# A change to a kernel

A Trainium2 kernel in Tile. Each change is traced through the code before it is run; then its result is given, and at the end why.

## The inputs

From the reference program:

~~~python
D_MODEL = 2048
BATCH = 1
SEQ = 512
DEPTH = 2
HEAD_DIM = 128
N_HEADS_NA = 6
N_HEADS_DIL = 6
N_HEADS_MEM = 4
W_NA = N_HEADS_NA * HEAD_DIM
W_DIL = N_HEADS_DIL * HEAD_DIM
W_MEM = N_HEADS_MEM * HEAD_DIM
MIX_WIDTH = W_NA + W_DIL + W_MEM
IN_SPLITS = (W_NA,) * 4 + (W_DIL,) * 4 + (W_MEM,) * 2
IN_COLS = sum(IN_SPLITS)
N_MEM = 256
GRID_W = 64
NA_WIN_ROWS = 8
NA_WIN_COLS = 16
NA_QCOL_BLOCK = 16
NA_KCOL_BLOCK = 32
DIL_CONFIGS = ((128, 1), (512, 4), (2048, 16))
ROPE_THETA = 10000.0
EPS = 1e-6
NEG = -1e30
SCALE = HEAD_DIM ** -0.5
kernel_name = "hybrid_natten_dilated_memory_encoder"
_drawn_inputs = setup_inputs
def setup_inputs(seed: int = 0) -> dict:
    key = jax.random.key(seed)
    ks = jax.random.split(key, 10)
    f32 = jnp.float32
    x = jax.random.normal(ks[0], (BATCH, SEQ, D_MODEL), f32)
    mem = jax.random.normal(ks[1], (BATCH, N_MEM, D_MODEL), f32)
    norm_g = 1.0 + 0.02 * jax.random.normal(ks[2], (DEPTH, D_MODEL), f32)
    w_in = jax.random.normal(ks[3], (DEPTH, D_MODEL, IN_COLS), f32) * D_MODEL ** -0.5
    na_rpb = 0.02 * jax.random.normal(ks[4], (DEPTH, N_HEADS_NA, 2 * NA_WIN_ROWS - 1, 2 * NA_WIN_COLS - 1), f32)
    mem_norm_g = 1.0 + 0.02 * jax.random.normal(ks[5], (D_MODEL,), f32)
    w_mem_kv = jax.random.normal(ks[6], (DEPTH, D_MODEL, 2 * W_MEM), f32) * D_MODEL ** -0.5
    w_out = jax.random.normal(ks[7], (DEPTH, MIX_WIDTH, D_MODEL), f32) * MIX_WIDTH ** -0.5
    final_g = 1.0 + 0.02 * jax.random.normal(ks[8], (D_MODEL,), f32)
    return {"x": x, "mem": mem, "norm_g": norm_g, "w_in": w_in, "na_rpb": na_rpb,
            "mem_norm_g": mem_norm_g, "w_mem_kv": w_mem_kv, "w_out": w_out, "final_g": final_g}
def setup_inputs(seed=0):
    import zlib
    import numpy as np
    out = dict(_drawn_inputs(seed))
    spreads = {}
    factors = {'norm_g': 8.0, 'na_rpb': 8.0, 'mem_norm_g': 8.0, 'final_g': 2.864}
    for name, (base, spread) in spreads.items():
        noise = np.random.default_rng([zlib.crc32(name.encode()), seed]).standard_normal(out[name].shape)
        drawn = base * np.exp(spread * noise) if base else spread * noise
        out[name] = __import__('jax').numpy.asarray(drawn.astype(out[name].dtype))
    for name, factor in factors.items():
        out[name] = (out[name] * factor).astype(out[name].dtype)
    return out
~~~

## The kernel

This version passes the check below.

~~~python
import math
from contextlib import ExitStack
import concourse.bass as bass
import concourse.tile as tile
from concourse import mybir
from concourse.masks import make_identity
from concourse._compat import with_exitstack
F32 = mybir.dt.float32
F32R = mybir.dt.float32r
I32 = mybir.dt.int32
BF16 = mybir.dt.bfloat16
AF = mybir.ActivationFunctionType
ALU = mybir.AluOpType
AX = mybir.AxisListType
PSUM = bass.MemoryType.PSUM
DRAM = bass.MemoryType.DRAM
P = 128
T = 512
D = 2048
KO = D // P
NL = 2
H_NA, H_DL, H_M = 6, 6, 4
NMEM = 256
SCALE = P ** -0.5
EPS = 1e-6
NEG = -1e30
W_HALF = 1024
AHEAD = 3
W_BUFS = 4
U_BUFS = 62
LAST = 2
NA_TIMES = (5.0, 1.3, 2.5)
DIL_TIMES = (7.0, 1.3, 3.0)
MEM_TIMES = (4.0, 0.7, 3.0)
FIRST_LOADS = (1, 3, 2, 2, 2, 2, 2, 2)
SEQ = (
    [("v", 0)]
    + [(s, h) for h in range(2) for s in ("naq", "nak")]
    + [("mk", h) for h in range(H_M)]
    + [("mv", 0)]
    + [("mq", h) for h in range(H_M)]
    + [(s, h) for h in range(2, 4) for s in ("naq", "nak")]
    + [("v", 1)]
    + [(s, h) for h in range(4, 6) for s in ("naq", "nak")]
    + [(s, h) for h in range(2) for s in ("dlq", "dlk")]
    + [("v", 2)]
    + [(s, h) for h in range(2, 6) for s in ("dlq", "dlk")]
    + [("g", j) for j in range(16)]
    + [("o", j) for j in range(16)]
)
MIX = [("m", h) for h in range(H_M)] + [("na", h) for h in range(H_NA)] + [("dl", h) for h in range(H_DL)]
NA_KB = [(0, 2), (0, 3), (1, 4), (2, 4)]
NA_OFF = [384, 0, 0, 640]
@with_exitstack
def hybrid_kernel(ctx: ExitStack, tc: tile.TileContext, xT, memT, gains, rpbw, wts, cs_tab, dil_tab, na_tab, outT):
    nc = tc.nc
    cpool = ctx.enter_context(tc.tile_pool(name="cpool", bufs=1))
    sb = ctx.enter_context(tc.tile_pool(name="sb", bufs=2))
    ps = ctx.enter_context(tc.tile_pool(name="ps", bufs=1, space=PSUM))
    dpool = ctx.enter_context(tc.tile_pool(name="dpool", bufs=1, space=DRAM))
    uid = [0]
    def nm(s):
        uid[0] += 1
        return f"{s}_{uid[0]}"
    def f32t(tag, bufs, n=T):
        return sb.tile([P, n], F32, tag=tag, bufs=bufs, name=nm(tag))
    def f32rt(tag, bufs, n=T):
        return sb.tile([P, n], F32R, tag=tag, bufs=bufs, name=nm(tag))
    def u32():
        return f32t("u", U_BUFS)
    def u32r():
        return f32rt("u", U_BUFS)
    def tmp(n=T):
        return sb.tile([P, T], F32, tag="tmp", bufs=4, name=nm("tmp"))[:, :n]
    def acc_bank():
        return ps.tile([P, T], F32, tag="acc", bufs=4, name=nm("acc"))
    def sc_bank():
        return ps.tile([P, T], F32, tag="sc", bufs=3, name=nm("sc"))
    def stat():
        return sb.tile([P, 1], F32, tag="stat", bufs=24, name=nm("stat"))
    ident = cpool.tile([P, P], F32, tag="ident", name="ident")
    make_identity(nc, ident)
    ones = cpool.tile([P, P], F32, tag="ones", name="ones")
    nc.gpsimd.memset(ones, 1.0)
    g_sb = cpool.tile([P, 4 * KO], F32, tag="g_sb", name="g_sb")
    nc.sync.dma_start(out=g_sb, in_=gains)
    dil_sb = cpool.tile([P, 7 * P], F32, tag="dil_sb", name="dil_sb")
    namask = cpool.tile([P, 7 * P], F32, tag="namask", name="namask")
    rope_c = cpool.tile([P, T], F32, tag="rope_c", name="rope_c")
    rope_s = cpool.tile([P, T], F32, tag="rope_s", name="rope_s")
    rstd = cpool.tile([P, T], F32, tag="rstd", name="rstd")
    rstd_tok = cpool.tile([P, 4], F32, tag="rstd_tok", name="rstd_tok")
    rstd_m = cpool.tile([P, NMEM], F32, tag="rstd_m", name="rstd_m")
    rstd_mtok = cpool.tile([P, 2], F32, tag="rstd_mtok", name="rstd_mtok")
    ssq = cpool.tile([P, T], F32, tag="ssq", name="ssq")
    xs = dpool.tile([KO, P, T], F32, tag="xs", name="xs")
    stream = []
    for layer in range(NL):
        at = 0
        for key in SEQ:
            tiles = 4 if key[0] in ("v", "mv") else 1
            if layer + 1 < NL or key not in [("o", j) for j in range(KO - LAST, KO)]:
                stream += [(layer, key, at + i // 2, i % 2) for i in range(2 * tiles)]
            at += tiles
    ready = []
    used = [0]
    first_loads = []
    def load_half(layer, at, half, pieces=1):
        raw, hi, lo = f32t("wr", W_BUFS, W_HALF), f32rt("wh", W_BUFS, W_HALF), f32rt("wl", W_BUFS, W_HALF)
        n = W_HALF // pieces
        for c in range(0, W_HALF, n):
            nc.sync.dma_start(out=raw[:, c:c + n], in_=wts[layer, at, :, half * W_HALF + c:half * W_HALF + c + n])
            split(raw[:, c:c + n], hi[:, c:c + n], lo[:, c:c + n])
        return hi, lo
    def next_half(layer, key):
        n = used[0]
        assert stream[n][:2] == (layer, key)
        while len(ready) < min(n + 1 + AHEAD, len(stream)):
            m = len(ready)
            if m < len(FIRST_LOADS):
                for _ in range(FIRST_LOADS[m]):
                    first_loads.pop(0)()
            ready.append(load_half(stream[m][0], stream[m][2], stream[m][3], 2 if m == 0 else 1))
        used[0] += 1
        w, ready[n] = ready[n], None
        return w
    def split(x, hi, lo):
        nc.scalar.copy(hi, x)
        nc.vector.tensor_tensor(lo, x, hi.bitcast(F32), ALU.subtract)
        return hi, lo
    def split_scaled(x, g, hi, lo):
        nc.scalar.activation(hi, x, AF.Copy, scale=g)
        nc.vector.scalar_tensor_tensor(lo, x, g, hi.bitcast(F32), ALU.mult, ALU.subtract)
        return hi, lo
    clock = [0.0]
    steps = []
    def pump():
        while steps and steps[0][0] <= clock[0]:
            steps.pop(0)[1]()
    def flush():
        while steps:
            steps.pop(0)[1]()
    def mm3(out, a, b, start, stop):
        nc.tensor.matmul(out, lhsT=a[0], rhs=b[0], start=start, stop=False)
        nc.tensor.matmul(out, lhsT=a[0], rhs=b[1], start=False, stop=False)
        nc.tensor.matmul(out, lhsT=a[1], rhs=b[0], start=False, stop=stop)
        clock[0] += 3 * out.shape[-1] / 2400.0
    def gemm_t(l, key, act, n=T):
        acc = acc_bank()
        for half in range(2):
            hi, lo = next_half(l, key)
            for k8 in range(8):
                ko = half * 8 + k8
                sl = slice(k8 * P, (k8 + 1) * P)
                mm3(acc[:, :n], (hi[:, sl], lo[:, sl]), act[ko], ko == 0, ko == KO - 1)
                pump()
        return acc
    def gemm_v(l, key, act, ntok, hook=None):
        accs = [acc_bank() for _ in range(ntok)]
        for q in range(8):
            hi, lo = next_half(l, key)
            if hook is not None:
                hook(q)
            for t in range(ntok):
                ts = slice(t * P, (t + 1) * P)
                for kk in range(2):
                    ko = 2 * q + kk
                    sl = slice(kk * 512, (kk + 1) * 512)
                    mm3(accs[t], (act[ko][0][:, ts], act[ko][1][:, ts]), (hi[:, sl], lo[:, sl]),
                        ko == 0, ko == KO - 1)
                    pump()
        return accs
    def add_square(src, first, n=T, acc=None):
        acc = ssq if acc is None else acc
        if first:
            nc.scalar.activation(acc[:, :n], src, AF.Square)
        else:
            sq = tmp(n)
            nc.scalar.activation(sq, src, AF.Square)
            nc.vector.tensor_tensor(acc[:, :n], acc[:, :n], sq, ALU.add)
    def rsqrt(out, src_ps, n):
        a = sb.tile([P, 4], F32, tag="rs", bufs=4, name=nm("rs"))[:, :n]
        nc.vector.tensor_scalar(a, src_ps, 1.0 / D, EPS, ALU.mult, ALU.add)
        u = sb.tile([P, 4], F32, tag="rs", bufs=4, name=nm("rs"))[:, :n]
        nc.vector.tensor_single_scalar(u.bitcast(I32), a.bitcast(I32), 1, op=ALU.logical_shift_right)
        nc.vector.tensor_scalar(out.bitcast(I32), u.bitcast(I32), -1.0, 1597463007.0, ALU.mult, ALU.add)
        for _ in range(3):
            nc.vector.tensor_tensor(u, out, out, ALU.mult)
            nc.vector.scalar_tensor_tensor(u, u, -0.5, a, ALU.mult, ALU.mult)
            nc.vector.scalar_tensor_tensor(out, u, 1.5, out, ALU.add, ALU.mult)
    def rms_scales(bc, tok, n, *accs):
        nt = n // P
        pt = sc_bank()
        for t in range(nt):
            for i, acc in enumerate(accs):
                nc.tensor.matmul(pt[:, t:t + 1], lhsT=acc[:, t * P:(t + 1) * P], rhs=ones[:, 0:1],
                                 start=i == 0, stop=i == len(accs) - 1)
        rsqrt(tok, pt[:, :nt], nt)
        pb = sc_bank()
        for t in range(nt):
            dg = sb.tile([P, P], F32, tag="dg", bufs=2, name=nm("dg"))
            nc.vector.tensor_scalar(dg, ident, tok[:, t:t + 1], None, ALU.mult)
            nc.tensor.matmul(pb[:, t * P:(t + 1) * P], lhsT=ones, rhs=dg, start=True, stop=True)
        if bc is not None:
            nc.scalar.copy(bc, pb[:, :n])
        return pb
    def attend(q, score, v, order, first, gap, wait):
        out = u32()
        probs, pts, bank = {}, {}, []
        def scores(qt):
            probs[qt] = score(qt)
        def transposes(n):
            tr = sc_bank()
            qs = order[n][1]
            w = len(qs) * P
            for i, (qt, col) in enumerate(qs):
                nc.tensor.transpose(tr[:, i * P:(i + 1) * P], probs[qt][:, col:col + P], ident)
            clock[0] += len(qs) * 0.107
            pts[n] = split(tr[:, :w], f32rt("pth", 2)[:, :w], f32rt("ptl", 2)[:, :w])
        def values(n):
            kt, qs = order[n]
            if n == 0:
                bank.append(ps.tile([P, T], F32, tag="pv", bufs=1, name=nm("pv")))
            c0 = qs[0][0] * P
            mm3(bank[0][:, c0:c0 + len(qs) * P], v[kt], pts.pop(n), n == 0, n == len(order) - 1)
            if n == len(order) - 1:
                nc.scalar.copy(out, bank[0])
        at = clock[0] + first
        for qt in range(4):
            steps.append((at, lambda qt=qt: scores(qt)))
            at += gap
        at += wait
        for n in range(len(order) + 1):
            if n < len(order):
                steps.append((at, lambda n=n: transposes(n)))
            if n > 0:
                steps.append((at, lambda n=n - 1: values(n)))
            at += 2 * gap
        steps.sort(key=lambda s: s[0])
        return out
    def softmax(s, w, neg_max, scale, src):
        l = stat()
        nc.scalar.activation(s[:, :w], src, AF.Exp, bias=neg_max, scale=scale, accum_out=l)
        r = stat()
        nc.vector.reciprocal(r, l)
        nc.vector.tensor_scalar(s[:, :w], s[:, :w], r, None, ALU.mult)
        return s
    def biased_scores(q, k, qt, k0, k1, bias):
        w = k1 - k0
        sc = sc_bank()
        qs = slice(qt * P, (qt + 1) * P)
        mm3(sc[:, :w], (q[0][:, qs], q[1][:, qs]), (k[0][:, k0:k1], k[1][:, k0:k1]), True, True)
        s = f32t("p", 4)
        neg_max = stat()
        nc.vector.tensor_tensor_reduce(out=s[:, :w], in0=sc[:, :w], in1=bias, scale=-1.0, scalar=3e38,
                                       op0=ALU.add, op1=ALU.min, accum_out=neg_max)
        return softmax(s, w, neg_max, -1.0, s[:, :w])
    def na_head(l, h, q, k, v):
        e = sb.tile([P, 384], F32, tag="e", bufs=2, name=nm("e"))
        nc.sync.dma_start(out=e, in_=rpbw[l, h])
        nab = sb.tile([P, 7 * P], F32, tag="nab", bufs=1, name=nm("nab"))
        ev = e.rearrange("p (r u c) -> p u r c", r=8, u=3)
        def score(cb):
            if cb == 0:
                for off, b0, nb in ((0, 0, 3), (384, 1, 2), (640, 0, 2)):
                    o = nab[:, off:off + nb * P].rearrange("p (u r c) -> p u r c", u=nb, r=8)
                    m = namask[:, off:off + nb * P].rearrange("p (u r c) -> p u r c", u=nb, r=8)
                    nc.gpsimd.tensor_tensor(o, ev[:, b0:b0 + nb], m, ALU.add)
            k0, k1 = NA_KB[cb]
            w = (k1 - k0) * P
            return biased_scores(q, k, cb, k0 * P, k1 * P, nab[:, NA_OFF[cb]:NA_OFF[cb] + w])
        order = []
        for kt in (0, 3, 1, 2):
            order.append((kt, [(cb, (kt - NA_KB[cb][0]) * P) for cb in range(4) if NA_KB[cb][0] <= kt < NA_KB[cb][1]]))
        return attend(q, score, v, order, *NA_TIMES)
    def dil_head(q, k, v):
        def score(qt):
            return biased_scores(q, k, qt, 0, T, dil_sb[:, (3 - qt) * P:(7 - qt) * P])
        return attend(q, score, v, [(kt, [(qt, kt * P) for qt in range(4)]) for kt in range(4)], *DIL_TIMES)
    def mem_head(q, mk, v):
        def score(qt):
            sc = sc_bank()
            qs = slice(qt * P, (qt + 1) * P)
            mm3(sc[:, :NMEM], (q[0][:, qs], q[1][:, qs]), mk, True, True)
            neg_max = stat()
            nc.vector.tensor_reduce(neg_max, sc[:, :NMEM], AX.X, ALU.max, negate=True)
            return softmax(f32t("p", 4), NMEM, neg_max, 1.0, sc[:, :NMEM])
        return attend(q, score, v, [(kt, [(qt, kt * P) for qt in range(4)]) for kt in range(2)], *MEM_TIMES)
    def act_tile(l, ko, x):
        return split_scaled(x, g_sb[:, l * KO + ko:l * KO + ko + 1], u32r(), u32r())
    xraw = []
    def load_x():
        x = f32t("p", 4)
        nc.sync.dma_start(out=x, in_=xT[len(xraw)])
        xraw.append(x)
    first_loads += [load_x] * KO
    act = []
    for l in range(NL):
        mem = []
        macc = sb.tile([P, NMEM], F32, tag="e", bufs=2, name=nm("macc")) if l == 0 else None
        def memory_tile():
            raw = u32()
            k2 = len(mem) // 2
            nc.sync.dma_start(out=raw.rearrange("p (k n) -> p k n", k=2),
                              in_=memT[2 * k2:2 * k2 + 2].rearrange("k p n -> p k n"))
            hi, lo = u32r(), u32r()
            for i in range(2):
                ko, c = 2 * k2 + i, slice(i * NMEM, (i + 1) * NMEM)
                mem.append(split_scaled(raw[:, c], g_sb[:, 2 * KO + ko:2 * KO + ko + 1], hi[:, c], lo[:, c]))
                if l == 0:
                    add_square(raw[:, c], ko == 0, NMEM, macc)
        def beside_first(q):
            if l == 0:
                for ko in range(len(act), min(2 * q + 4, KO)):
                    x = xraw[ko]
                    act.append(act_tile(0, ko, x))
                    add_square(x, ko == 0)
            if q == (6 if l == 0 else 1):
                rms_scales(rstd, rstd_tok, T, ssq)
        def qk_tile(key, scale):
            acc = gemm_t(l, key, act)
            t = u32()
            nc.vector.scalar_tensor_tensor(t, acc, scale, rstd, ALU.mult, ALU.mult)
            return split(t, u32r(), u32r())
        def rope_tile(key, scale):
            acc = gemm_t(l, key, act)
            t, u = u32(), tmp()
            nc.vector.scalar_tensor_tensor(t, acc, scale, rope_c, ALU.mult, ALU.mult)
            nc.vector.scalar_tensor_tensor(u[64:], acc[:64], scale, rope_s[:64], ALU.mult, ALU.mult)
            nc.vector.scalar_tensor_tensor(u[:64], acc[64:], scale, rope_s[64:], ALU.mult, ALU.mult)
            nc.vector.tensor_tensor(t, t, u, ALU.add)
            return split(t, u32r(), u32r())
        def v_split(accs, scales):
            out = []
            for t, acc in enumerate(accs):
                out.append(split_scaled(acc, scales[:, t:t + 1], u32r(), u32r()))
            return out
        def head_v(v, i):
            return [(hi[:, i * P:(i + 1) * P], lo[:, i * P:(i + 1) * P]) for hi, lo in v]
        def memory_heads():
            if l == 0:
                rms_scales(rstd_m, rstd_mtok, NMEM, macc)
            mk = []
            for h in range(H_M):
                if h % 2 == 0:
                    hi, lo = u32r(), u32r()
                t = tmp(NMEM)
                c = slice((h % 2) * NMEM, (h % 2 + 1) * NMEM)
                acc = gemm_t(l, ("mk", h), mem, NMEM)
                nc.vector.tensor_tensor(t, acc[:, :NMEM], rstd_m, ALU.mult)
                mk.append(split(t, hi[:, c], lo[:, c]))
            mv = v_split(gemm_v(l, ("mv", 0), mem, 2), rstd_mtok)
            for h in range(H_M):
                o["m", h] = mem_head(qk_tile(("mq", h), SCALE), mk[h], head_v(mv, h))
        o = {}
        for n in range(H_NA + H_DL):
            if n % 4 == 0:
                v = v_split(gemm_v(l, ("v", n // 4), act, 4, beside_first if n == 0 else None), rstd_tok)
                if n == 0:
                    if l == 0:
                        nc.sync.dma_start(out=namask, in_=na_tab)
                        nc.sync.dma_start(out=dil_sb, in_=dil_tab)
                    nc.sync.dma_start(out=rope_c, in_=cs_tab[0])
                    nc.sync.dma_start(out=rope_s, in_=cs_tab[1])
                    nc.gpsimd.tensor_tensor(rope_c, rope_c, rstd, ALU.mult)
                    nc.gpsimd.tensor_tensor(rope_s, rope_s, rstd, ALU.mult)
            if n == 2:
                memory_heads()
            if n < H_NA:
                q = qk_tile(("naq", n), SCALE)
                k = qk_tile(("nak", n), 1.0)
                for _ in range(4 if n < 2 else 0):
                    memory_tile()
                o["na", n] = na_head(l, n, q, k, head_v(v, n % 4))
            else:
                q = rope_tile(("dlq", n - H_NA), SCALE)
                k = rope_tile(("dlk", n - H_NA), 1.0)
                o["dl", n - H_NA] = dil_head(q, k, head_v(v, n % 4))
        mix = []
        for j, head in enumerate(MIX):
            acc = gemm_t(l, ("g", j), act)
            z, e = tmp(), tmp()
            nc.vector.tensor_tensor(z, acc, rstd, ALU.mult)
            nc.scalar.activation(e, z, AF.Exp, scale=-1.0)
            nc.vector.tensor_scalar(e, e, 1.0, None, ALU.add)
            nc.vector.reciprocal(e, e)
            y = o[head]
            nc.vector.tensor_tensor(y, y, z, ALU.mult)
            nc.vector.tensor_tensor(y, y, e, ALU.mult)
            mix.append(split(y, u32r(), u32r()))
        assert not steps
        act = []
        out = []
        for j in range(KO if l + 1 < NL else KO - LAST):
            old = f32t("p", 4)
            nc.sync.dma_start(out=old, in_=xT[j] if l == 0 else xs[j])
            acc = gemm_t(l, ("o", j), mix)
            x = u32()
            nc.vector.tensor_tensor(x, acc, old, ALU.add)
            add_square(x, j == 0)
            if l + 1 < NL:
                nc.sync.dma_start(out=xs[j], in_=x)
                act.append(act_tile(l + 1, j, x))
            else:
                nc.scalar.activation(x, x, AF.Copy, scale=g_sb[:, 3 * KO + j:3 * KO + j + 1])
                out.append(x)
    cols = range(KO - LAST, KO)
    olds, ws = [], []
    for j in cols:
        old = f32t("p", 4)
        nc.sync.dma_start(out=old, in_=xs[j])
        olds.append(old)
        ws.append([])
        for c in range(4):
            raw = u32()
            nc.sync.dma_start(out=raw, in_=wts[NL - 1, 80 - KO + j, :, c * T:(c + 1) * T])
            ws[-1].append(split(raw, u32r(), u32r()))
        out.append(u32())
    n = T // 2
    spans = [slice(0, n), slice(n, T)]
    squares = [[ssq[:, ts]] for ts in spans]
    def project(half, i):
        ts, j = spans[half], cols[i]
        acc = acc_bank()
        for ko in range(KO):
            w, sl = ws[i][ko // 4], slice(ko % 4 * P, (ko % 4 + 1) * P)
            mm3(acc[:, :n], (w[0][:, sl], w[1][:, sl]), (mix[ko][0][:, ts], mix[ko][1][:, ts]), ko == 0, ko == KO - 1)
        x = out[j][:, ts]
        nc.vector.tensor_tensor(x, acc[:, :n], olds[i][:, ts], ALU.add)
        sq = tmp(n)
        nc.scalar.activation(sq, x, AF.Square)
        squares[half].append(sq)
        nc.scalar.activation(x, x, AF.Copy, scale=g_sb[:, 3 * KO + j:3 * KO + j + 1])
    def scales(half):
        return rms_scales(None, rstd_tok[:, 2 * half:2 * half + 2], n, *squares[half])
    def finish(half, bc):
        ts = spans[half]
        for j, x in enumerate(out):
            nc.vector.tensor_tensor(x[:, ts], x[:, ts], bc[:, :n], ALU.mult)
            queue = nc.sync if j % 2 == 0 else nc.scalar
            queue.dma_start(out=outT[j][:, ts], in_=x[:, ts])
    project(0, 0)
    project(0, 1)
    project(1, 0)
    bc = scales(0)
    project(1, 1)
    finish(0, bc)
    finish(1, scales(1))
ROWS, GRID_W, CB = 8, 64, 16
def _tables(np):
    tok = np.arange(T).reshape(ROWS, 4, CB).transpose(1, 0, 2).reshape(T)
    half = P // 2
    inv = np.power(np.float32(10000.0), -np.arange(half, dtype=np.float32) / np.float32(half)).astype(np.float32)
    ang = tok.astype(np.float32)[None, :] * inv[:, None]
    cos, sin = np.cos(ang).astype(np.float32), np.sin(ang).astype(np.float32)
    cs = np.stack([np.concatenate([cos, cos]), np.concatenate([sin, -sin])])
    r, c = np.divmod(np.arange(P), CB)
    dlt = ((r[None, None] - r[:, None, None]) * GRID_W + (np.arange(7)[None, :, None] - 3) * CB
           + c[None, None] - c[:, None, None])
    n = (np.abs(dlt) <= 64).astype(int) + ((dlt % 4 == 0) & (np.abs(dlt) <= 256)) + (dlt % 16 == 0)
    dil = np.array([NEG, 0.0, math.log(2.0), math.log(3.0)], np.float32)[n].reshape(P, 7 * P)
    na = []
    for cb, blocks in ((1, (0, 1, 2)), (0, (0, 1)), (3, (2, 3))):
        col = cb * CB + c
        start = np.clip(col - CB // 2, 0, GRID_W - CB)
        for kb in blocks:
            kc = kb * CB + c
            ok = (kc[None] >= start[:, None]) & (kc[None] < start[:, None] + CB)
            na.append(np.where(ok, 0.0, NEG).astype(np.float32))
    return tok, cs, dil, np.concatenate(na, axis=1)
def _layout(np, i):
    tok, cs, dil, na = _tables(np)
    w_in, w_kv, w_out = (np.asarray(i[k], np.float32) for k in ("w_in", "w_mem_kv", "w_out"))
    start = {}
    at = 0
    for name, width in zip(("naq", "nak", "nav", "nag", "dlq", "dlk", "dlv", "dlg", "mq", "mg"),
                           (768,) * 8 + (512,) * 2):
        start[name] = at
        at += width
    wts = np.empty((NL, 80, P, D), np.float32)
    for l in range(NL):
        at = 0
        vcols = np.concatenate([w_in[l][:, start["nav"]:start["nav"] + 768],
                                w_in[l][:, start["dlv"]:start["dlv"] + 768]], axis=1)
        rows = np.concatenate([np.arange(P) + {"m": 12, "na": 0, "dl": 6}[s] * P + h * P for s, h in MIX])
        for s, j in SEQ:
            if s in ("v", "mv"):
                a = w_kv[l][:, 512:] if s == "mv" else vcols[:, j * 512:(j + 1) * 512]
                wts[l, at:at + 4] = a.reshape(4, 4, P, 512).transpose(0, 2, 1, 3).reshape(4, P, D)
                at += 4
                continue
            if s == "mk":
                a = w_kv[l][:, j * P:(j + 1) * P]
            elif s == "o":
                a = w_out[l][rows, j * P:(j + 1) * P]
            elif s == "g":
                head, h = MIX[j]
                c0 = start[head + "g"] + h * P if head != "m" else start["mg"] + h * P
                a = w_in[l][:, c0:c0 + P]
            else:
                a = w_in[l][:, start[s] + j * P:start[s] + (j + 1) * P]
            wts[l, at] = a.reshape(KO, P, P).transpose(1, 0, 2).reshape(P, D)
            at += 1
    gains = np.concatenate([np.asarray(g, np.float32).reshape(KO, P).T for g in
                            (i["norm_g"][0], i["norm_g"][1], i["mem_norm_g"], i["final_g"])], axis=1)
    pad = np.pad(np.asarray(i["na_rpb"], np.float32), ((0, 0), (0, 0), (0, 0), (16, 16)))
    rpbw = np.stack([pad[:, :, 7 - r:15 - r, 15 - c:63 - c] for r in range(ROWS) for c in range(CB)],
                    axis=2).reshape(NL, H_NA, P, ROWS * 48)
    return {
        "xT": np.ascontiguousarray(np.asarray(i["x"], np.float32)[0][tok].T).reshape(KO, P, T),
        "memT": np.ascontiguousarray(np.asarray(i["mem"], np.float32)[0].T).reshape(KO, P, NMEM),
        "gains": np.ascontiguousarray(gains),
        "rpbw": np.ascontiguousarray(rpbw),
        "wts": wts,
        "cs": np.ascontiguousarray(cs),
        "dil": np.ascontiguousarray(dil),
        "na": np.ascontiguousarray(na),
    }, tok
def kernel(**inputs):
    import numpy as np
    import concourse.bacc as bacc
    from concourse.bass_utils import run_bass_kernel_spmd
    arrays, tok = _layout(np, inputs)
    nc = bacc.Bacc("TRN2", target_bir_lowering=False, num_devices=1, dynamic_dma_scratch_size=1024)
    feeds, args = {}, []
    for name, a in arrays.items():
        feeds[f"in_{name}"] = a
        args.append(nc.dram_tensor(f"in_{name}", a.shape, F32, kind="ExternalInput").ap())
    args.append(nc.dram_tensor("outT", (KO, P, T), F32, kind="ExternalOutput").ap())
    with tile.TileContext(nc) as tc:
        hybrid_kernel(tc, *args)
    r = run_bass_kernel_spmd(nc, [feeds], core_ids=[0])
    got = np.asarray(r.results[0]["outT"]).reshape(D, T)
    out = np.empty((1, T, D), np.float32)
    out[0, tok] = got.T
    return out
~~~

## The check

Each version is built for the chip and then run in the instruction-level simulator with its race detector on. The run must end, and the outputs must be finite and agree with the reference within bounds. A version can fail by a data race, a semaphore race, a deadlock, NaN or inf, wrong values, a read of memory that it has not written, or a refusal by the build. The simulator fills memory that was never written with NaN and refuses most reads of bytes that still belong to an earlier tile. Tile gives a tile its slot at its first write; tiles of one tag take their slots in the order in which the code first writes them, while other ready work may be reordered; a deadlock over slots is found when the kernel is built. The race detector takes semaphore waits and drains, with what follows from them, as order. Queue order serves between TensorE's matmuls and transposes, except in the row-tile case below; on another engine it does not order a compute instruction's write after an earlier compute instruction's read, whatever the distance. It also counts as data races, when nothing orders them, two engines on one PSUM bank and 32-partition quadrant, reads included; two matmuls from different row tiles of one tiling mode into one bank and quadrant; and two Pool instructions in which different Q7 cores both read or both write the same 16 partitions, the cores being counted from each operand's start partition. A wait on an engine's compute instruction covers its earlier compute instructions. Most reads of SBUF or PSUM bytes last written under another tensor's name are refused, padding included.

## Change 1, to the kernel above

~~~diff
--- before.py
+++ after.py
@@ -48,6 +48,9 @@
     + [("g", j) for j in range(16)]
     + [("o", j) for j in range(16)]
 )
+WPOS = {}
+for _key in SEQ:
+    WPOS[_key] = sum(4 if s in ("v", "mv") else 1 for s, _ in SEQ[:len(WPOS)])
 MIX = [("m", h) for h in range(H_M)] + [("na", h) for h in range(H_NA)] + [("dl", h) for h in range(H_DL)]
 NA_KB = [(0, 2), (0, 3), (1, 4), (2, 4)]
 NA_OFF = [384, 0, 0, 640]
@@ -182,8 +185,7 @@
         a = sb.tile([P, 4], F32, tag="rs", bufs=4, name=nm("rs"))[:, :n]
         nc.vector.tensor_scalar(a, src_ps, 1.0 / D, EPS, ALU.mult, ALU.add)
         u = sb.tile([P, 4], F32, tag="rs", bufs=4, name=nm("rs"))[:, :n]
-        nc.vector.tensor_single_scalar(u.bitcast(I32), a.bitcast(I32), 1, op=ALU.logical_shift_right)
-        nc.vector.tensor_scalar(out.bitcast(I32), u.bitcast(I32), -1.0, 1597463007.0, ALU.mult, ALU.add)
+        nc.vector.tensor_scalar(out.bitcast(I32), a.bitcast(I32), -0.5, 1597463007.0, ALU.mult, ALU.add)
         for _ in range(3):
             nc.vector.tensor_tensor(u, out, out, ALU.mult)
             nc.vector.scalar_tensor_tensor(u, u, -0.5, a, ALU.mult, ALU.mult)
@@ -294,6 +296,7 @@
         nc.sync.dma_start(out=x, in_=xT[len(xraw)])
         xraw.append(x)
     first_loads += [load_x] * KO
+    cols_at = {KO - LAST - 5: KO - LAST, KO - LAST - 3: KO - LAST + 1}
     act = []
     for l in range(NL):
         mem = []
@@ -338,8 +341,6 @@
         def head_v(v, i):
             return [(hi[:, i * P:(i + 1) * P], lo[:, i * P:(i + 1) * P]) for hi, lo in v]
         def memory_heads():
-            if l == 0:
-                rms_scales(rstd_m, rstd_mtok, NMEM, macc)
             mk = []
             for h in range(H_M):
                 if h % 2 == 0:
@@ -347,6 +348,8 @@
                 t = tmp(NMEM)
                 c = slice((h % 2) * NMEM, (h % 2 + 1) * NMEM)
                 acc = gemm_t(l, ("mk", h), mem, NMEM)
+                if l == 0 and h == 0:
+                    rms_scales(rstd_m, rstd_mtok, NMEM, macc)
                 nc.vector.tensor_tensor(t, acc[:, :NMEM], rstd_m, ALU.mult)
                 mk.append(split(t, hi[:, c], lo[:, c]))
             mv = v_split(gemm_v(l, ("mv", 0), mem, 2), rstd_mtok)
@@ -366,11 +369,11 @@
                     nc.gpsimd.tensor_tensor(rope_s, rope_s, rstd, ALU.mult)
             if n == 2:
                 memory_heads()
+            for _ in range(4 if n < 2 else 0):
+                memory_tile()
             if n < H_NA:
                 q = qk_tile(("naq", n), SCALE)
                 k = qk_tile(("nak", n), 1.0)
-                for _ in range(4 if n < 2 else 0):
-                    memory_tile()
                 o["na", n] = na_head(l, n, q, k, head_v(v, n % 4))
             else:
                 q = rope_tile(("dlq", n - H_NA), SCALE)
@@ -391,7 +394,17 @@
         assert not steps
         act = []
         out = []
+        olds, ws = {}, {}
         for j in range(KO if l + 1 < NL else KO - LAST):
+            if l + 1 == NL and j in cols_at:
+                i = cols_at[j]
+                olds[i] = f32t("old", LAST)
+                nc.sync.dma_start(out=olds[i], in_=xs[i])
+                ws[i] = []
+                for c in range(4):
+                    raw = u32()
+                    nc.sync.dma_start(out=raw, in_=wts[l, WPOS["o", i], :, c * T:(c + 1) * T])
+                    ws[i].append(split(raw, u32r(), u32r()))
             old = f32t("p", 4)
             nc.sync.dma_start(out=old, in_=xT[j] if l == 0 else xs[j])
             acc = gemm_t(l, ("o", j), mix)
@@ -405,28 +418,18 @@
                 nc.scalar.activation(x, x, AF.Copy, scale=g_sb[:, 3 * KO + j:3 * KO + j + 1])
                 out.append(x)
     cols = range(KO - LAST, KO)
-    olds, ws = [], []
-    for j in cols:
-        old = f32t("p", 4)
-        nc.sync.dma_start(out=old, in_=xs[j])
-        olds.append(old)
-        ws.append([])
-        for c in range(4):
-            raw = u32()
-            nc.sync.dma_start(out=raw, in_=wts[NL - 1, 80 - KO + j, :, c * T:(c + 1) * T])
-            ws[-1].append(split(raw, u32r(), u32r()))
-        out.append(u32())
+    out += [u32() for _ in cols]
     n = T // 2
     spans = [slice(0, n), slice(n, T)]
     squares = [[ssq[:, ts]] for ts in spans]
-    def project(half, i):
-        ts, j = spans[half], cols[i]
+    def project(half, j):
+        ts = spans[half]
         acc = acc_bank()
         for ko in range(KO):
-            w, sl = ws[i][ko // 4], slice(ko % 4 * P, (ko % 4 + 1) * P)
+            w, sl = ws[j][ko // 4], slice(ko % 4 * P, (ko % 4 + 1) * P)
             mm3(acc[:, :n], (w[0][:, sl], w[1][:, sl]), (mix[ko][0][:, ts], mix[ko][1][:, ts]), ko == 0, ko == KO - 1)
         x = out[j][:, ts]
-        nc.vector.tensor_tensor(x, acc[:, :n], olds[i][:, ts], ALU.add)
+        nc.vector.tensor_tensor(x, acc[:, :n], olds[j][:, ts], ALU.add)
         sq = tmp(n)
         nc.scalar.activation(sq, x, AF.Square)
         squares[half].append(sq)
@@ -435,15 +438,16 @@
         return rms_scales(None, rstd_tok[:, 2 * half:2 * half + 2], n, *squares[half])
     def finish(half, bc):
         ts = spans[half]
-        for j, x in enumerate(out):
-            nc.vector.tensor_tensor(x[:, ts], x[:, ts], bc[:, :n], ALU.mult)
-            queue = nc.sync if j % 2 == 0 else nc.scalar
-            queue.dma_start(out=outT[j][:, ts], in_=x[:, ts])
-    project(0, 0)
-    project(0, 1)
-    project(1, 0)
+        for j0 in range(0, KO, 4):
+            y = f32t("wr", W_BUFS, W_HALF).rearrange("p (j n) -> p j n", j=4)
+            for j in range(4):
+                nc.vector.tensor_tensor(y[:, j], out[j0 + j][:, ts], bc[:, :n], ALU.mult)
+            nc.sync.dma_start(out=outT[j0:j0 + 4, :, ts].rearrange("j p n -> p j n"), in_=y)
+    project(0, cols[0])
+    project(0, cols[1])
+    project(1, cols[0])
     bc = scales(0)
-    project(1, 1)
+    project(1, cols[1])
     finish(0, bc)
     finish(1, scales(1))
 ROWS, GRID_W, CB = 8, 64, 16
~~~

### Trace

1. The diff, hunk by hunk.
 - `WPOS`: table from SEQ key to weight-tile index.
 - `rsqrt`: two integer steps become one `tensor_scalar`; tag `rs` unchanged, `u` now first written by the square.
 - `cols_at`: {9: 14, 11: 15}.
 - `rms_scales(rstd_m, ...)` moves behind the first `mk` gemm (tags `sc`, `dg`, `rs`; reads `macc`).
 - `memory_tile` moves ahead of `qk_tile` for n = 0, 1 (tags `u`, `tmp`, `e`).
 - In the last layer's output loop, the loads of columns 14 and 15 move to j = 9 and j = 11 (tag `u`); their residuals go to a new tag `old`, `f32t("old", LAST)`, instead of `p`.
 - `project` is indexed by column; `out` gains two tiles at the end.
 - `finish` stages four tiles in `wr` and stores with one DMA.

2. `WPOS`. The right side is evaluated before the key is inserted, so `len(WPOS)` is the count of earlier keys, and all SEQ keys differ. Widths: v 3×4 = 12, mv 4, na 12, mk 4, mq 4, dl 12, g 16, which makes 64 before the o keys. `WPOS["o", 14]` = 78, and the old `80 - KO + j` gives 78 too. The tables agree.

3. `rsqrt`. The new line computes bits × -0.5 + 1597463007. The Trainium skill states that the Vector engine computes in fp32 and converts integers, exact only below 2^24. The bits are near 1e9, so rounding is to tens of units out of 2^23 per binade, which is a relative seed error around 1e-5. The seed's own error is a few percent, and three Newton steps follow. `u` is written by `tensor_tensor(u, out, out, ALU.mult)` before `scalar_tensor_tensor(u, u, ...)` reads it. No unwritten read results.

4. Moved `rms_scales`. Who needs `rstd_m` first? `nc.vector.tensor_tensor(t, acc[:, :NMEM], rstd_m, ALU.mult)`, directly after the new call at h = 0. `rstd_mtok` is read only in the `mv` split. `macc` is complete once all 16 `mem` entries exist, which precedes the gemm. `macc` holds one of the two `e` slots longer; head 1's `e` takes the slot of head 0's `e`, released at head 0's `score(0)`, and head 2's `e` is written after `memory_heads`. That order has no cycle.

5. Moved `memory_tile`: can the 62 `u` slots lock? At n = 0: act 32 + v 8 = 40, four memory tiles add 8 → 48, q0 and k0 add 4 → 52. At n = 1 the memory tiles come first: before the fourth, 58 live, plus raw, hi, lo = 61, leaving 60. The naq1 gemm lasts 10.24 of clock, and head 0's four scores fall at 5.0 to 8.9, so q0 and k0 (4 slots) have their last readers before the split of q1: 56 + t, hi, lo = 59, then 58. With `out` of head 0 written (59), k1's t, hi, lo reach 62. The limit is met exactly and not passed.

6. `u` slots in the output phase of layer 1. mix holds 32; x0 to x8 make 41. Column 14 adds 8 → 49 (peak 50 with one raw). x9, x10 → 51. Column 15 → 59, peak 60. x11 to x13 → 62. `out[14]`, first written in `project(0, cols[0])`, needs a 63rd: which release gives it? `project(1, cols[0])` is the last reader of `ws[14]`, and its matmuls need only a bank of the four `acc` banks, not the evacuation of `out[14]`. Tile may run those ready matmuls first, and the slots of `ws[14]` then serve. The old order also reached 64 tiles there, so this count does not contradict the constant 62.

7. `finish`. `y` is [128, 1024] viewed as j = 4, n = 256; four writes fill it, then the DMA reads it whole. `bc` is the single PSUM input of the Vector instruction, which the Trainium skill allows. `outT[j0:j0 + 4, :, ts]` rearranged is [128, 4, 256], the shape of `y`. Eight such tiles cycle through four `wr` slots, whose weight readers are finished.

8. The new tag `old`: does SBUF still have room? Two tiles [128, 512] fp32 need 2 × 2048 = 4096 bytes per partition on top of everything open. The sum is taken without any padding.
 - cpool: ident 512, ones 512, g_sb 256, dil_sb 3584, namask 3584, rope_c 2048, rope_s 2048, rstd 2048, rstd_tok 16, rstd_m 1024, rstd_mtok 8, ssq 2048. Sum 17688.
 - wr, wh, wl: 3 × 4 × 4096 = 49152.
 - u: 62 × 2048 = 126976.
 - tmp: 4 × 2048 = 8192. p: 8192. pth and ptl: 4 × 2048 = 8192.
 - e: 2 × 1536 = 3072. nab: 3584. dg: 2 × 512 = 1024.
 - stat: 24 × 4 = 96. rs: 4 × 16 = 64.
 The sb sum is 49152 + 126976 + 8192 × 3 + 3072 + 3584 + 1024 + 160 = 208544. Before the change the total is 226232.

9. The limit. The Trainium skill gives 224 KiB active per partition on trn2, 229376 bytes, less the DMA descriptor scratch; the kernel asks for `dynamic_dma_scratch_size=1024`, which leaves 228352. Before the change 226232 fits with 2120 left (padding stat and rs entries to 32 bytes would use 736 of these, and two small constants 40 more). After the change: 226232 + 4096 = 230328. That exceeds 228352 by 1976 bytes, and exceeds the bare 229376 by 952 even if no scratch is reserved at all.

10. Does anything give bytes back? The `p` tag keeps `bufs=4`, since `old = f32t("p", 4)` in the loop and the heads still use it. `U_BUFS` and `W_BUFS` are unchanged, no tag is removed, and both pools stay open through `ctx.enter_context`, so `old` cannot reuse a closed pool. Without `offset=`, slots are shared only within a tag. The new tag therefore has no place.

11. Weighing. The index table, the seed, the moved statistics, the slot counts and the grouped store all hold. The space overflow does not depend on a schedule and is met during the build, before any instruction could run. The forecast is a refusal by the build for lack of SBUF space.

Verdict before the run: the build refuses it (chance of passing: 4 in 100).

### Result

The version was refused by the build.

~~~text
ValueError: Not enough space for pool "sb" with 208.375 kb per partition, max_allocated=0 in MemoryType.SB. There was 205.53125 kb per partition left
  Pool allocated at kernel.py:61
  line 535, in kernel: hybrid_kernel(tc, *args)
~~~

## Trying a fix

Steps 8 to 10 found it: 208.375 kb is all of pool "sb", tag `old` and step 9's padding included; 205.53125 kb is what remained for it. A repair must house two residuals in existing slots; `pth` has two, idle after the heads, without narrowing `p`.

~~~diff
--- before.py
+++ after.py
@@ -399,5 +399,5 @@
             if l + 1 == NL and j in cols_at:
                 i = cols_at[j]
-                olds[i] = f32t("old", LAST)
+                olds[i] = f32t("pth", LAST)
                 nc.sync.dma_start(out=olds[i], in_=xs[i])
                 ws[i] = []
~~~

Dropping `old` returns 4096 bytes: 213376 falls to 209280 against 210464, leaving 1184. `pth` has equal size and exactly two slots, whose last readers precede `assert not steps`; `u` already mixes F32 with F32R. The hidden risk is the `u` count, 62 before `out[14]`: the matmuls of `project(1, cols[0])` must free `ws[14]` first, as the passing kernel already required. Grouped stores and the new seed are also untested, so a pass is likely but not certain. Chance of passing: 85 in 100.

The patched version passed the check.

The run confirms that the build accepts the pool without `old`, and that no slot deadlock, race or wrong value stood behind the refusal in the simulator; the patched version was not run on a chip. The patch cures the fault for the check. It gives up only the residuals' tag of their own; their early loads and the four slots of `p` stay. No hunk was tested alone, so the seed is not proven separately. The try's "must" is too strong: a saving of at least 2912 bytes anywhere in the SBUF pools would also have left room for `old`.

## Why change 1 failed

The rule: without `offset=`, a pool needs, for each tag, the slot count times the padded size of the largest tile, and slots are shared only within a tag. `olds[i] = f32t("old", LAST)` therefore adds its two slots whole, even where slots of other tags lie idle. Before the change the residuals came from `f32t("p", 4)`, slots that were already paid for.

On a chip. The build refuses this version, so no program exists and nothing reaches a chip.

The trace in hindsight. The forecast was right. Steps 8 to 10 decided it: cpool 17688, `sb` 208544 and the 4096 for `old` recount correctly. The unpadded excess of 1976 becomes 2912 with 736 of padding in `sb`, 40 in `cpool` and 160 bytes that the printed lines do not explain.

Step 5 closes early with "The limit is met exactly and not passed." Through `k1` that holds, but `mk[0]` follows: act 32, v 8, mem 16, q1 and k1 4, out 1 make 61, and its hi and lo ask for 63 while three of head 1's scores are still to come. The kernel before the change has the same count there and passes.

The refused build left the 63rd slot of step 6 open. The patched version keeps those `u` lines and passes, so the slot is found.

Step 4 says that `rstd_mtok` is read only in the `mv` split. `rms_scales` itself reads it earlier, as `tok[:, t:t + 1]`, directly after writing it; the step's conclusion does not change.

To carry over. When a change adds a tag, raises a tag's `bufs` or enlarges its largest tile in a pool that nearly fills SBUF, add up `bufs` times the padded size of the largest tile over every tag, and compare the sum with what the other pools leave.
